# A change to a kernel

A Trainium2 kernel in Tile. Each change is traced through the code before it is run; then its result is given, and at the end why.

## The inputs

From the reference program:

~~~python
D_MODEL = 2048
BATCH = 1
SEQ = 256
DEPTH = 1
CHUNK = 64
Q_BLOCK = 128
ATT_HEADS = 4
ATT_HEAD_DIM = 128
ATT_V_DIM = 2 * ATT_HEAD_DIM
ATT_WIDTH = ATT_HEADS * ATT_V_DIM
ROPE_THETA = 10000.0
CONV_CH = D_MODEL - ATT_WIDTH
CONV_WIDTH = 31
QK_COLS = ATT_HEADS * 2 * ATT_HEAD_DIM
IN_COLS = 2 * QK_COLS + ATT_WIDTH + 2 * CONV_CH
MIX_WIDTH = ATT_WIDTH + CONV_CH
FFN_HIDDEN = int(math.ceil(8 * D_MODEL / 3 / 256) * 256)
EPS = 1e-6
LN_EPS = 1e-5
kernel_name = "hybrid_diffattn_conformerconv_block"
_drawn_inputs = setup_inputs
def setup_inputs(seed: int = 0) -> dict:
    key = jax.random.key(seed)
    ks = jax.random.split(key, 20)
    f32 = jnp.float32
    L = DEPTH
    d = ATT_HEAD_DIM
    nrm = lambda k, shape, s: jax.random.normal(k, shape, f32) * s
    return {
        "x": jax.random.normal(ks[0], (BATCH, SEQ, D_MODEL), f32),
        "norm1_g": 1.0 + nrm(ks[1], (L, D_MODEL), 0.02),
        "w_in": nrm(ks[2], (L, D_MODEL, IN_COLS), D_MODEL ** -0.5),
        "q_norm_g": 1.0 + nrm(ks[3], (L, d), 0.02),
        "k_norm_g": 1.0 + nrm(ks[4], (L, d), 0.02),
        "lambda_q1": nrm(ks[5], (L, d), 0.1),
        "lambda_k1": nrm(ks[6], (L, d), 0.1),
        "lambda_q2": nrm(ks[7], (L, d), 0.1),
        "lambda_k2": nrm(ks[8], (L, d), 0.1),
        "subln_g": 1.0 + nrm(ks[9], (L, ATT_V_DIM), 0.02),
        "conv_w": nrm(ks[10], (L, CONV_WIDTH, 1, CONV_CH), CONV_WIDTH ** -0.5),
        "conv_b": nrm(ks[11], (L, CONV_CH), 0.02),
        "conv_ln_g": 1.0 + nrm(ks[12], (L, CONV_CH), 0.02),
        "conv_ln_b": nrm(ks[13], (L, CONV_CH), 0.02),
        "w_out": nrm(ks[14], (L, MIX_WIDTH, D_MODEL), MIX_WIDTH ** -0.5),
        "norm2_g": 1.0 + nrm(ks[15], (L, D_MODEL), 0.02),
        "w_gate": nrm(ks[16], (L, D_MODEL, FFN_HIDDEN), D_MODEL ** -0.5),
        "w_up": nrm(ks[17], (L, D_MODEL, FFN_HIDDEN), D_MODEL ** -0.5),
        "w_down": nrm(ks[18], (L, FFN_HIDDEN, D_MODEL), FFN_HIDDEN ** -0.5),
    }
def setup_inputs(seed=0):
    import zlib
    import numpy as np
    out = dict(_drawn_inputs(seed))
    spreads = {}
    factors = {'norm1_g': 2.857,
     'q_norm_g': 5.88,
     'k_norm_g': 5.66,
     'lambda_k2': 3.823,
     'subln_g': 5.333,
     'conv_b': 3.369,
     'conv_ln_g': 6.362,
     'conv_ln_b': 7.004,
     'norm2_g': 4.373}
    for name, (base, spread) in spreads.items():
        noise = np.random.default_rng([zlib.crc32(name.encode()), seed]).standard_normal(out[name].shape)
        drawn = base * np.exp(spread * noise) if base else spread * noise
        out[name] = __import__('jax').numpy.asarray(drawn.astype(out[name].dtype))
    for name, factor in factors.items():
        out[name] = (out[name] * factor).astype(out[name].dtype)
    return out
~~~

## The kernel

This version passes the check below. Parts that the changes do not touch are left out, as marked.

~~~python
import math
from collections import deque
from contextlib import ExitStack
import numpy as np
import concourse.bass as bass
import concourse.tile as tile
from concourse import mybir
from concourse.masks import make_identity
from concourse._compat import with_exitstack
F32 = mybir.dt.float32
F32R = mybir.dt.float32r
AF = mybir.ActivationFunctionType
ALU = mybir.AluOpType
AX = mybir.AxisListType
P = 128
D = 2048
S = 256
NM = S // P
CHUNK = 64
H = 4
DH = 128
E = 2 * DH
CC = 1024
NCT = CC // P
W = 31
FF = 5632
KD = D // P
N = 512
LINE = 128
EDGE = 320
EPS = 1e-6
LN_EPS = 1e-5
LAMBDA_INIT = 0.8 - 0.6 * math.exp(0.0)
THETA = 10000.0
MASKED = -1.0e30
ROWS = (("norm1_g", "g1", KD), ("norm2_g", "g2", KD), ("subln_g", "sg", 2),
        ("conv_b", "cb", NCT), ("conv_ln_g", "lg", NCT), ("conv_ln_b", "lb", NCT))
VECS = ("q_norm_g", "k_norm_g", "lambda_q1", "lambda_k1", "lambda_q2", "lambda_k2")
NR = sum(n for _, _, n in ROWS)
AT = {key: sum(n for _, _, n in ROWS[:i]) for i, (_, key, _) in enumerate(ROWS)}
NK = 2
WARM = 17
NARROW = 2
WIDE = 4
XLOADS = {0: range(0, 1), 2: range(1, 2), 4: range(2, 4), 6: range(4, 8), 8: range(8, 12), 10: range(12, 16)}
XSQUARES = 4
XWHOLE = 40
OPENING = 2 * NARROW + WIDE - NARROW + (KD - WIDE) // NK
CONV_TILES = 2
AHEAD = 2
RAW_BUFS = 5
AUX = 4
LAG = (1, 3, 3)
COPY_LAG = 2
HL_BUFS = 3
KTILE_US = 1.335
TAP_US = 0.396
CHAIN_US = 0.127
LO_US = 0.568
FGROUPS = (4, 4, 3)
HK = KD // 2
NS = 4
REST = [k for k in range(KD) if k % HK >= NS]
TWOS = [tuple(REST[i : i + 2]) for i in range(0, len(REST), 2)]
BY_DMA = dict(g=TWOS[:2], u=TWOS[1::2])
ORDER = "sggsggsuusuu"
ORDERS = {0: "gugsgsgsusuu", 1: "gsggsgsuusuu"}
HD = N // P
NDS = (4, 4, 3)
PASS_PAIRS = ((4, 4), (4, 4), (2, 3))
DORDERS = {4: (ORDER, ORDER), 3: ("gguusggsuu", "gsgsgsuuu")}
HD_LAG = 3
DOWN_BY_DMA = {4: (dict(g=(0, 1), u=(1,)),) * 2, 3: (dict(g=(), u=()), dict(g=(0, 1), u=()))}
Q1, Q6, Q7, Q5, Q2, Q4, Q3, QX = range(8)
PRODUCTS = ((Q6, 5, 1), (Q7, 6, 2), (Q5, 4, 3), (Q4, 3, 0), (Q1, 0, 5), (Q2, 1, 6), (Q3, 2, 4))
SUMMED = 4
HI_AHEAD, LO_AHEAD = 3, 2
PAIR_BUFS = 2
SILU_LAG = 1
FIRSTS = [sum(FGROUPS[: g + 1]) for g in range(len(FGROUPS))]
def rope_constants():
    inv = np.float32(THETA) ** (-np.arange(0, DH, 2, dtype=np.float32) / np.float32(DH))
    ang = np.arange(S, dtype=np.float32)[:, None] * inv[None, :].astype(np.float32)
    c, s = np.cos(ang), np.sin(ang)
    return np.ascontiguousarray(
        np.stack([np.concatenate([c, c], -1), np.concatenate([-s, s], -1)], 1).astype(np.float32)
    )
def w_in_columns():
    q, k, v, a, g = (np.arange(1024) + 1024 * i for i in range(5))
    c = CONV_TILES * P
    conv = [part[i : i + c] for i in range(0, CC, c) for part in (g, a)]
    return np.concatenate([*conv, k[:N], q[:N], k[N:], q[N:], v])
@with_exitstack
def tile_block(
    ctx: ExitStack,
    tc: tile.TileContext,
    x, xt, w_in, conv_w, w_out, w_gate, w_up, w_down, gains, vecs, rope, out,
):
    nc = tc.nc
    PSUM = bass.MemoryType.PSUM
    act, dve, pool, pe, sp = nc.scalar, nc.vector, nc.gpsimd, nc.tensor, nc.sync
    const = ctx.enter_context(tc.tile_pool(name="const", bufs=1))
    lhs = ctx.enter_context(tc.tile_pool(name="lhs", bufs=KD // 2))
    wp = ctx.enter_context(tc.tile_pool(name="wp", bufs=4))
    early = ctx.enter_context(tc.tile_pool(name="early", bufs=2))
    prestack, keepstack = ExitStack(), ExitStack()
    ctx.enter_context(tc.tile_pool(name="edge", bufs=1, side="right")).tile([P, EDGE // 4], F32, tag="edge", name="edge")
    keep = keepstack.enter_context(tc.tile_pool(name="keep", bufs=1, side="right"))
    small = keepstack.enter_context(tc.tile_pool(name="small", bufs=4, side="right"))
    pre = prestack.enter_context(tc.tile_pool(name="pre", bufs=2))
    acc_ps = ctx.enter_context(tc.tile_pool(name="acc", bufs=4, space=PSUM))
    aux_ps = ctx.enter_context(tc.tile_pool(name="aux", bufs=AUX, space=PSUM))
    h = [keep.tile([P, D], F32, tag=f"h{m}", name=f"h{m}") for m in range(NM)]
    away = ctx.enter_context(tc.tile_pool(name="away", bufs=1, space=bass.MemoryType.DRAM))
    hd = [away.tile([P, D], F32, tag=f"hd{m}", name=f"hd{m}") for m in range(NM)]
    ident = const.tile([P, P], F32, tag="ident", name="ident")
    make_identity(nc, ident)
    neghalf = const.tile([P, 8], F32, tag="neghalf", name="neghalf")
    pool.memset(neghalf, -0.5)
    def warm_up(n):
        warm = aux_ps.tile([P, N], F32, tag="aux", name="ps_warm")
        for _ in range(n):
            pe.transpose(warm[:, :P], ident, ident)
    warm_up(WARM)
    cols = const.tile([P, NR], F32, tag="cols", name="cols")
    act.dma_start(out=cols, in_=gains)
    act.copy(small.tile([P, 8], F32, tag="rsq", name="first"), neghalf)
    def col(key, k):
        return cols[:, AT[key] + k : AT[key] + k + 1]
    cw = pre.tile([P, LINE * 2], F32, tag="cw", name="cw", bufs=1)[:, : NCT * W].rearrange("p (c w) -> p c w", c=NCT)
    gcs = {}
    neg_lam = const.tile([P, 1], F32, tag="neg_lam", name="neg_lam")
    rt = pre.tile([P, NM, 2, DH], F32, tag="vb", name="rt")
    gb = pre.tile([P, 2, DH], F32, tag="att", name="gb", bufs=4)
    lamv = pre.tile([P, 4, DH], F32, tag="vc", name="lamv")
    def late_loads():
        sp.dma_start(out=cw.rearrange("p c w -> p (c w)"), in_=conv_w)
        for t, v in ((gb, vecs[:2]), (lamv, vecs[2:])):
            sp.dma_start(out=t, in_=v.rearrange("(o v) d -> o v d", o=1).to_broadcast(list(t.shape)))
        for m in range(NM):
            sp.dma_start(out=rt[:, m], in_=rope[m * P : (m + 1) * P])
    def late_constants():
# ... lines 143 to 147 left out
        for i, key in enumerate("qk"):
            for m in range(NM):
                t = pre.tile([P, 2, DH], F32, tag=f"gcs{key}{m}", name=f"gcs{key}{m}", bufs=1)
# ... lines 151 to 154 left out
        lp = pre.tile([P, 2, DH], F32, tag="att", name="lp", bufs=4)
# ... lines 156 to 159 left out
    ls = const.tile([P, 2], F32, tag="ls", name="ls")
    def negative_lambda():
        le = const.tile([P, 2], F32, tag="le", name="le")
        act.activation(le, ls, AF.Exp)
        pool.tensor_tensor(neg_lam, le[:, 1:2], le[:, 0:1], ALU.subtract)
        pool.tensor_scalar(neg_lam, neg_lam, 1.0, -LAMBDA_INIT, ALU.mult, ALU.add)
    def rsqrt_mean(dst, ss, n, eps):
        k = dst.shape[-1]
        t = small.tile([P, 8], F32, tag="rsq", name="rsq")
        pool.tensor_scalar(t[:, :k], ss, 1.0 / n, eps, ALU.mult, ALU.add)
        pool.tensor_tensor(dst, t[:, :k], neghalf[:, :k], ALU.pow)
    halves = {}
    def lhs_pair(pfx, k):
        if k % 2 == 0:
            halves[pfx] = lhs_two(pfx, k)
        return tuple(t[:, k % 2, :] for t in halves[pfx])
    def lhs_two(pfx, k):
        return tuple(lhs.tile([P, 2, S], F32R, tag=f"l{x}", name=f"{pfx}{x}{k}") for x in ("hi", "lo"))
    def split_scaled(pair, src, scale):
        hi, lo = pair
        act.activation(hi, src, AF.Copy, scale=scale)
        dve.scalar_tensor_tensor(lo, src, scale, hi.bitcast(F32), ALU.mult, ALU.subtract)
    running = []
    def start(gen):
        running.append(gen)
    def resume():
        chunks_done[0] += 1
        for g in list(running):
            if next(g, StopIteration) is StopIteration:
                running.remove(g)
    def lag(n):
        for _ in range(n):
            yield
    held = [0]
    def room(n, hold=0):
        while held[0] + n > AUX:
            yield
        held[0] += hold
    side = []
    credit = [0.0]
    turn = [0]
    def spend(us):
        credit[0] -= us
    def run_side():
        credit[0] = min(credit[0] + KTILE_US, KTILE_US)
        while side and credit[0] > 0:
            side_step()
    def side_step():
        two = side[:2]
        turn[0] += 1
        q = two[turn[0] % len(two)]
        spend(TAP_US if len(two) > 1 else TAP_US + CHAIN_US)
        q.popleft()()
        if not q:
            side.remove(q)
    chunks = []
    before = {}
    def block(w, cols, ks, xs, done=None, bkey=None, first=True, last=True, spare=False, cuts=()):
        ks = list(ks)
        cols = [(cols, N)] if isinstance(cols, int) else cols
# ... lines 220 to 231 left out
    def load_chunk(c):
        view = lambda t: t.rearrange("p (k n) -> p k n", n=c["width"])[:, : c["nk"]]
        c["view"] = view
        if c.get("spare_raw"):
            c["raw"] = view(early.tile([P, 4 * N], F32, tag="wb", name="raw")[:, : NK * N])
        else:
            c["raw"] = view(wp.tile([P, NK * N], F32, tag="raw", name="raw", bufs=RAW_BUFS))
        o = 0
        rows = c["w"].rearrange("(k p) n -> p k n", p=P)
        for col, n in c["cols"]:
            sp.dma_start(out=c["raw"][:, :, o : o + n], in_=rows[:, c["rows"], col : col + n])
            o += n
    def round_chunk(c):
        c["hi"] = c["view"](wp.tile([P, NK * N], F32R, tag="whi", name="whi", bufs=HL_BUFS))
        act.copy(c["hi"], c["raw"])
        if c["by_dma"]:
            c["lo"] = c["view"](wp.tile([P, NK * N], F32R, tag="wlo", name="wlo", bufs=HL_BUFS))
            act.activation(c["lo"], c["raw"], AF.Copy, scale=-1.0)
            pool.dma_start(out=c["lo"], in_=c["raw"].bitcast(F32R), accum_op=ALU.add)
    def split_chunk(c):
        if not c["by_dma"]:
            c["lo"] = c["view"](wp.tile([P, NK * N], F32R, tag="wlo", name="wlo", bufs=HL_BUFS))
            dve.tensor_tensor(c["lo"], c["raw"], c["hi"].bitcast(F32), ALU.subtract)
            spend(LO_US * c["nk"] * c["width"] / N)
    def operand(xs, k):
        while (pair := xs(k)) is None:
            while side:
                side_step()
            resume()
        return pair
    accs = {}
    def multiply(c):
        hi, lo = c["hi"], c["lo"]
        key = c["bkey"]
        if c["first"]:
            if c["spare"]:
                while held[0] + NM > AUX:
                    resume()
                held[0] += NM
                accs[key] = [aux_ps.tile([P, N], F32, tag="aux", name="acc") for _ in range(NM)]
            else:
                accs[key] = [acc_ps.tile([P, N], F32, tag="acc", name="acc") for _ in range(NM)]
# ... lines 274 to 276 left out
        def first_half(m, j):
            ms = slice(m * P, (m + 1) * P)
            xhi, xlo = operand(c["xs"], c["k0"] + j)
            pe.matmul(ps[m], xhi[:, ms], hi[:, j, :], start=c["first"] and j == 0, stop=False)
            pe.matmul(ps[m], xlo[:, ms], hi[:, j, :], start=False, stop=False)
        def second_half(m, j):
            ms = slice(m * P, (m + 1) * P)
            xhi, _ = operand(c["xs"], c["k0"] + j)
            pe.matmul(ps[m], xhi[:, ms], lo[:, j, :], start=False, stop=c["last"] and j == nk - 1)
        if c is chunks[-1]:
            for m in range(NM):
                for half in (first_half, second_half):
                    for j in range(nk):
                        half(m, j)
        else:
            for j in range(nk):
                for m in range(NM):
                    first_half(m, j)
            resume()
            run_side()
            for m in range(NM):
                for j in range(nk):
                    second_half(m, j)
        resume()
        run_side()
        if c["done"]:
            start(c["done"](ps))
    def multiply_wide(c):
# ... lines 305 to 307 left out
        for ps, ms, cs in outs:
            pe.matmul(ps, xhi[:, ms], c["hi"][:, 0, cs], start=False, stop=False)
            pe.matmul(ps, xlo[:, ms], c["hi"][:, 0, cs], start=False, stop=False)
        resume()
        run_side()
        for ps, ms, cs in outs:
            pe.matmul(ps, xhi[:, ms], c["lo"][:, 0, cs], start=False, stop=False)
        resume()
        run_side()
    def run_chunks():
        n = len(chunks)
        i = j = 0
        pairs = [k for k in range(n) if chunks[k].get("kind") == "s"]
        raws = [k for k in range(n) if chunks[k].get("kind") != "s" and not chunks[k].get("spare_raw")]
        loaded, split = set(), set()
        def load(k):
            if k not in loaded:
                loaded.add(k)
                if k in before:
                    before[k]()
                chunks[k]["load" if chunks[k].get("kind") != "s" else "fetch"](chunks[k])
        def split_next():
            chunks[j]["split"](chunks[j])
            split.add(j)
        ahead = [[k for k in which if k >= pairs[2]] for which in (raws, pairs)]
        place = [{k: a for a, k in enumerate(which)} for which in (raws, pairs)]
        def freed(side, t):
            which, bufs = ((raws, RAW_BUFS), (pairs, PAIR_BUFS))[side]
            if not ahead[side] or pairs[2] - 1 not in loaded:
                return None
            k = which[place[side][ahead[side][0]] - bufs]
            return k if k in split and (t >= k or not chunks[k]["by_dma"]) else None
        def load_freed(t):
            while True:
                ready = [(k, side) for side in range(2) if (k := freed(side, t)) is not None]
                if not ready:
                    return
                load(ahead[min(ready)[1]].pop(0))
        for t in range(n):
            hi_lead, lo_lead = lead(t)
            while j < min(i, t + 1 + lo_lead):
                split_next()
                j += 1
            load_freed(t)
            while i < min(n, t + 1 + hi_lead):
                load(i)
                for which in ahead:
                    if i in which:
                        which.remove(i)
                chunks[i]["round"](chunks[i])
                i += 1
                if hi_lead == lo_lead:
                    split_next()
                    j += 1
            while j < min(n, t + 1 + lo_lead):
                split_next()
                j += 1
            load_freed(t)
            chunks[t]["multiply"](chunks[t])
            if chunks[t].get("prompt") and chunks[t]["done"]:
                resume()
        while running:
            resume()
    xT = {}
    rstd1s = const.tile([P, NM], F32, tag="rstd1", name="rstd1")
    rstd1 = [rstd1s[:, m : m + 1] for m in range(NM)]
    eps1s = const.tile([P, NM], F32, tag="eps1", name="eps1")
    eps1 = [eps1s[:, m : m + 1] for m in range(NM)]
    def square_sum(src, accum, **kw):
        junk = keep.tile([P, N], F32, tag="junk", name="junk")
        act.activation(junk[:, : src.shape[-1]], src, AF.Square, accum_out=accum, **kw)
    qkT = {key: pre.tile([P, 2 * H, S], F32, tag=f"{key}T", name=f"{key}T", bufs=1) for key in "qk"}
    def x_load(ks):
        half = qkT["qk"[ks[0] // 8]]
        sp.dma_start(out=half[:, ks[0] % 8 : ks[-1] % 8 + 1, :], in_=xt[:, ks[0] : ks[-1] + 1, :])
    def x_split(ks):
        for k in ks:
            xT[k] = lhs_pair("x", k)
            split_scaled(xT[k], qkT["qk"[k // 8]][:, k % 8, :], col("g1", k))
    def x_square(n):
        part = lambda i: qkT["qk"[i // 2]][:, i % 2 * XSQUARES : (i % 2 + 1) * XSQUARES, :]
        act.activation(part(n), part(n), AF.Square)
        if n:
            dve.tensor_tensor(part(0), part(0), part(n), ALU.add)
    def x_norm():
        for n in range(KD // XSQUARES):
            while len(xT) < (n + 1) * XSQUARES:
                yield
            x_square(n)
# ... lines 397 to 402 left out
        ps = aux_ps.tile([P, N], F32, tag="aux", name="ps_n")
        for m in range(NM):
            pe.matmul(ps[:, m : m + 1], sq[:, 0, m * P : (m + 1) * P], neghalf[:, :1], start=True, stop=True)
        yield
        ss = small.tile([P, NM], F32, tag="ss1", name="ss1")
        act.copy(ss, ps[:, :NM])
        act.activation(small.tile([P, 8], F32, tag="first", name="first"), neghalf, AF.Sigmoid)
        rsqrt_mean(rstd1s, ss, -D / 2, EPS)
        pool.tensor_scalar(eps1s, ss, -2.0 * EPS / D, EPS * EPS, ALU.mult, ALU.add)
        yield
        normed.append(True)
    normed = []
    chunks_done = [0]
    NB = N // P
    HN = N // 2
    UP = NB * (S + W - 1)
    upad = [pre.tile([P, -(-UP // LINE) * LINE], F32, tag=f"upad{b}", name=f"upad{b}", bufs=1)[:, :UP].rearrange(
# ... lines 420 to 422 left out
    y = pre.tile([P, NCT, S], F32, tag="y", name="y", bufs=1)
    def glu_done(c0, nct, ps):
        w = nct * P
        while not normed:
            yield
        yield
        sig = []
        for m in range(NM):
            sig.append(pre.tile([P, HN], F32, tag="p1", name="sig"))
# ... lines 432 to 434 left out
        for m in range(NM):
            u = pre.tile([P, HN], F32, tag="wt", name="u", bufs=4)
# ... lines 437 to 443 left out
        pt = aux_ps.tile([P, 2, S], F32, tag="aux", name="ps_u")
# ... lines 445 to 454 left out
    def tap(k, ct):
        src = upad[ct // NB][:, ct % NB, k : k + S]
        wk = cw[:, ct, k : k + 1]
        dve.scalar_tensor_tensor(y[:, ct, :], src, wk, y[:, ct, :], ALU.mult, ALU.add)
        if k == W - 1:
            tapped[ct // NB] += 1
            if tapped[ct // NB] == NB:
                start(conv_back(ct // NB))
    tapped = [0, 0]
    ytok = {}
    stats = [small.tile([P, 2, dve.BN_STATS_DIM], F32, tag=f"stats{m}", name=f"stats{m}", bufs=1) for m in range(NM)]
    mixc = {}
    mixa = {}
    def conv_back(b):
# ... lines 469 to 471 left out
        for m in range(NM):
            pt = aux_ps.tile([P, N], F32, tag="aux", name="ps_y")
# ... lines 474 to 489 left out
        act.activation(small.tile([P, 8], F32, tag="rsq", name="first"), neghalf, AF.Silu)
        mv = small.tile([P, NM, 2], F32, tag="mv", name="mv")
        for m in range(NM):
            dve.bn_aggr(mv[:, m, :], stats[m].rearrange("p a b -> p (a b)"))
        lnr = small.tile([P, NM], F32, tag="lnr", name="lnr")
        rsqrt_mean(lnr, mv[:, :, 1], 1.0, LN_EPS)
        lnb = small.tile([P, NM], F32, tag="lnb", name="lnb")
# ... lines 497 to 504 left out
        for b in range(2):
            for t in range(NB // 2):
                yield from room(1)
                pt = aux_ps.tile([P, 2, S], F32, tag="aux", name="ps_ln")
# ... lines 509 to 512 left out
                for j in range(2):
                    ct = b * NB + 2 * t + j
                    z = pre.tile([P, S], F32, tag="p1", name="z")
                    act.activation(z, pt[:, j, :], AF.Silu, bias=col("lb", ct), scale=col("lg", ct))
                    hi = keep.tile([P, S], F32R, tag="mchi", name=f"mchi{ct}", bufs=NCT)
                    lo = keep.tile([P, S], F32R, tag="mclo", name=f"mclo{ct}", bufs=NCT)
# ... lines 519 to 523 left out
    v_sb = [pre.tile([P, H * E], F32, tag=f"v{m}", name=f"v{m}", bufs=1) for m in range(NM)]
# ... lines 525 to 538 left out
    def qk_rows(key, b, m, ps):
        G = N // DH
        spend(1.65)
        ss = small.tile([P, G], F32, tag="ssq", name="ssq")
        for j in range(G):
            square_sum(ps[:, j * DH : (j + 1) * DH], ss[:, j : j + 1], scale=DH ** -0.5)
        f = small.tile([P, G], F32, tag="f" + key, name="f" + key, bufs=4)
# ... lines 546 to 550 left out
        t1 = pre.tile([P, G, DH], F32, tag="vb", name="t1")
        t2 = pre.tile([P, G, DH], F32, tag="vc", name="t2")
        tab = gcs[key, m]
        hd = DH // 2
        raw = ps.rearrange("p (g d) -> p g d", g=G)
# ... lines 556 to 566 left out
        pt = aux_ps.tile([P, G, P], F32, tag="aux", name="ps_qk")
# ... lines 568 to 575 left out
    eps_s = small.tile([P, H, NM], F32, tag="eps_s", name="eps_s", bufs=1)
    def attend_scores(hd):
# ... lines 578 to 580 left out
        for m in range(NM):
            L = (m + 1) * P
            sc = aux_ps.tile([P, 2, S], F32, tag="aux", name="ps_s")
# ... lines 584 to 590 left out
        for m in range(NM):
            L = (m + 1) * P
            sc = scs[m]
            dve.memset(sc[:CHUNK, :, L - CHUNK : L], MASKED)
            nmx = small.tile([P, 2], F32, tag="nmx", name="nmx")
# ... lines 596 to 602 left out
        for m in range(NM):
            L = (m + 1) * P
            pr = pre.tile([P, 2, S], F32, tag="pr", name="pr", bufs=4)
            sm = small.tile([P, 2], F32, tag="sm", name="sm")
# ... lines 607 to 614 left out
        for m in range(NM):
            L = (m + 1) * P
            r = small.tile([P, 1], F32, tag="r", name="r")
            c = small.tile([P, 1], F32, tag="a1", name="c")
            dve.reciprocal(r, sms[m][:, 1:2])
            dve.scalar_tensor_tensor(c, sms[m][:, 0:1], neg_lam, r, ALU.mult, ALU.mult)
            wt = pre.tile([P, S], F32, tag="wt", name="wt", bufs=4)
# ... lines 622 to 628 left out
        pt = aux_ps.tile([P, 3, P], F32, tag="aux", name="ps_wt")
# ... lines 630 to 635 left out
    def v_done(b, ps):
        yield
        for m in range(NM):
            act.activation(v_sb[m][:, b * N : (b + 1) * N], ps[m], AF.Copy, scale=rstd1[m])
        yield
        for hd in (2 * b, 2 * b + 1):
            start(attend_values(hd))
            yield
    def attend_values(hd):
        while hd not in wTs:
# ... lines 646 to 649 left out
        o = aux_ps.tile([P, NM, E], F32, tag="aux", name="ps_o")
# ... lines 651 to 655 left out
        ss = small.tile([P, NM], F32, tag="sso", name="sso")
        for m in range(NM):
            square_sum(o[:, m, :], ss[:, m : m + 1], scale=E ** -0.5)
        r = small.tile([P, NM], F32, tag="ro", name="ro")
# ... lines 660 to 662 left out
        for m in range(NM):
            at_ = pre.tile([P, E], F32, tag="att", name="att", bufs=4)
# ... lines 665 to 669 left out
        pt = aux_ps.tile([P, 2, S], F32, tag="aux", name="ps_at")
# ... lines 671 to 673 left out
        for e in range(2):
            mixa[2 * hd + e] = lhs_pair("a", 2 * hd + e) if hd >= 2 else tuple(
                keep.tile([P, S], F32R, tag=t, name=t, bufs=4) for t in ("mahi", "malo"))
            act.activation(mixa[2 * hd + e][0], pt[:, e, :], AF.Copy, scale=col("sg", e))
        for e in range(2):
            hi, lo = mixa[2 * hd + e]
            dve.scalar_tensor_tensor(lo, pt[:, e, :], col("sg", e), hi.bitcast(F32), ALU.mult, ALU.subtract)
        spend(-0.9)
    ss2 = [const.tile([P, 4], F32, tag=f"ss2_{m}", name=f"ss2_{m}") for m in range(NM)]
    rstd2s = const.tile([P, NM], F32, tag="rstd2", name="rstd2")
    rstd2 = [rstd2s[:, m : m + 1] for m in range(NM)]
    def h_squares(n, cs):
        for m in range(NM):
            square_sum(h[m][:, cs], ss2[m][:, n : n + 1])
            pool.dma_start(out=hd[m][:, cs], in_=h[m][:, cs])
    def out_done(n, ps):
        if not n:
            prestack.close()
            ffn["pool"] = fp = ctx.enter_context(tc.tile_pool(name="ffn", bufs=1))
            ffn["rows"] = fp.tile([P, 2, NS, S], F32, tag="wh", name="hn", bufs=2)
            for t in ("chi", "clo"):
                ffn[t] = fp.tile([P, len(REST), S], F32R, tag=t, name=t)
# ... lines 696 to 700 left out
        if n == D // N - 1:
            h_squares(n, cs)
            yield
            ss = small.tile([P, NM], F32, tag="ssh", name="ssh")
# ... lines 705 to 709 left out
        for t in range(0, N // P, 2):
            k = n * (N // P) + t
            yield from room(1)
            pt = aux_ps.tile([P, 2, S], F32, tag="aux", name="ps_h")
# ... lines 714 to 716 left out
            if k % HK < NS:
                rows = ffn["rows"][:, k // HK, k % HK : k % HK + 2, :]
                for i in range(2):
                    act.activation(rows[:, i, :], pt[:, i, :], AF.Copy, scale=col("g2", k + i))
            else:
                a = REST.index(k)
                hi, lo = (ffn[x][:, a : a + 2, :] for x in ("chi", "clo"))
                for i in range(2):
                    act.activation(hi[:, i, :], pt[:, i, :], AF.Copy, scale=col("g2", k + i))
                for i in range(2):
                    dve.scalar_tensor_tensor(lo[:, i, :], pt[:, i, :], col("g2", k + i), hi[:, i, :].bitcast(F32),
                                             ALU.mult, ALU.subtract)
                    plain[k + i] = (hi[:, i, :], lo[:, i, :])
            yield
        if n < D // N - 1:
            h_squares(n, cs)
        if n == HK * P // N:
            yield
            start(make_forms())
        if n == D // N - 1:
            yield
            yield
            keepstack.close()
            ffn["late"] = ctx.enter_context(tc.tile_pool(name="late", bufs=1, side="right"))
    ffn = {}
    plain = {}
    actT = {}
    def transposed(j, aa):
        last = j + 1 in FIRSTS and NDS[group_of(j)[0]] < HD
        b = j - group_of(j)[1]
        for t in range(N // P // 2):
            pool_, tag = (acc_ps, "acc") if last else (aux_ps, "aux")
            pt = pool_.tile([P, 2, S], F32, tag=tag, name="ps_a")
# ... lines 750 to 755 left out
            if b < 2 and 2 * t < nd:
                if not b and not t:
                    raw_act[g] = ffn["late"].tile([P, 2, nd, S], F32, tag="draw", name="raw_act")
                end = min(2 * t + 2, nd)
                act.copy(raw_act[g][:, b, 2 * t : end, :], pt[:, : end - 2 * t])
                if 2 * t + 2 <= PASS_PAIRS[g][0]:
                    yield from lag(3 if last else 6)
                if b and end == nd:
                    start(make_down_forms(g))
                if 2 * t + 2 <= PASS_PAIRS[g][0]:
                    continue
            hi, lo = lhs_two("a", j * (N // P) + 2 * t)
            act.copy(hi, pt)
            yield from lag(1 if last else 2)
            dve.tensor_tensor(lo, pt, hi.bitcast(F32), ALU.subtract)
            for i in range(2):
                actT[j * (N // P) + 2 * t + i] = (hi[:, i, :], lo[:, i, :])
            yield from lag(1 if last else 3 if closing(j) else 4)
    def closing(j):
        return j + 1 in FIRSTS and NDS[group_of(j)[0]] == HD
    def group_of(j):
        j0 = 0
        for g, nb in enumerate(FGROUPS):
            if j < j0 + nb:
                return g, j0
            j0 += nb
    raw_act = {}
    down_forms = {}
    def make_down_forms(g):
        nd = NDS[g]
        gap = lambda: lag(5 if FGROUPS[g] == 4 else 2)
        raw = raw_act.pop(g)
        a11, a21 = (raw[:, 0, :, m * P : (m + 1) * P] for m in range(NM))
        a12, a22 = (raw[:, 1, :, m * P : (m + 1) * P] for m in range(NM))
        one = lambda tag, dt, name: lhs.tile([P, 4, P], dt, tag=tag, name=name)[:, :nd]
        hi = [one("lhi", F32R, "dhi") for _ in range(4)]
        lo = [one("llo", F32R, "dlo") for _ in range(4)]
        f4, f5, f6, f2 = (one(t, F32, "dsums") for t in ("lhi", "lhi", "llo", "llo"))
        act.copy(hi[0], a11)
        dve.scalar_tensor_tensor(f4, a21, -1.0, a22, ALU.mult, ALU.subtract)
        yield from gap()
        act.copy(hi[1], a12)
        dve.scalar_tensor_tensor(f5, f4, -1.0, a11, ALU.mult, ALU.subtract)
        yield from gap()
        act.activation(hi[2], a22, AF.Copy, scale=-1.0)
        dve.tensor_tensor(f6, a11, a21, ALU.subtract)
        yield from gap()
        hs = ffn["late"].tile([P, 2, nd, P], F32R, tag="dhs", name="dhs")
        for i, f in ((0, f4), (1, f5)):
            act.copy(hs[:, i], f)
        dve.tensor_tensor(f2, a12, f5, ALU.subtract)
        yield from gap()
        act.copy(hi[3], f2)
        for i, a in ((0, a11), (1, a12)):
            dve.tensor_tensor(lo[i], a, hi[i].bitcast(F32), ALU.subtract)
            yield from gap()
        dve.scalar_tensor_tensor(lo[2], a22, -1.0, hi[2].bitcast(F32), ALU.mult, ALU.subtract)
        yield from gap()
        dve.tensor_tensor(lo[3], f2, hi[3].bitcast(F32), ALU.subtract)
        yield from gap()
        ls = ffn["late"].tile([P, 4, nd, P], F32R, tag="draw", name="dls")
        act.copy(ls[:, 3], f6)
        for i, (f, h) in enumerate(((f4, hs[:, 0]), (f5, hs[:, 1]), (f6, ls[:, 3]))):
            dve.tensor_tensor(ls[:, i], f, h.bitcast(F32), ALU.subtract)
            if i:
                yield from gap()
        down_forms[g] = {f: (hi[i], lo[i]) for i, f in enumerate((0, 1, 3, 2))}
        down_forms[g].update({4: (hs[:, 0], ls[:, 0]), 5: (hs[:, 1], ls[:, 1]), 6: (ls[:, 3], ls[:, 2])})
    forms = {}
    def make_forms():
        fp = ffn["pool"]
        rows = ffn["rows"]
        a11, a21 = (rows[:, 0, :, m * P : (m + 1) * P] for m in range(NM))
        a12, a22 = (rows[:, 1, :, m * P : (m + 1) * P] for m in range(NM))
        fhi = fp.tile([P, 7, NS, P], F32R, tag="fhi", name="fhi")
        flo = fp.tile([P, 7, NS, P], F32R, tag="flo", name="flo")
        f = fp.tile([P, 7, NS, P], F32, tag="wh", name="sums", bufs=2)
        dve.scalar_tensor_tensor(f[:, 4], a21, -1.0, a22, ALU.mult, ALU.subtract)
        dve.scalar_tensor_tensor(f[:, 5], f[:, 4], -1.0, a11, ALU.mult, ALU.subtract)
        act.copy(fhi[:, 0], a11)
        act.copy(fhi[:, 1], a12)
        act.activation(fhi[:, 3], a22, AF.Copy, scale=-1.0)
        yield
        dve.tensor_tensor(f[:, 6], a11, a21, ALU.subtract)
        dve.tensor_tensor(f[:, 2], a12, f[:, 5], ALU.subtract)
        yield
        act.copy(fhi[:, 4:7], f[:, 4:7])
        act.copy(fhi[:, 2], f[:, 2])
        for i, a in ((0, a11), (1, a12)):
            dve.tensor_tensor(flo[:, i], a, fhi[:, i].bitcast(F32), ALU.subtract)
        yield
        dve.scalar_tensor_tensor(flo[:, 3], a22, -1.0, fhi[:, 3].bitcast(F32), ALU.mult, ALU.subtract)
        dve.tensor_tensor(flo[:, 2], f[:, 2], fhi[:, 2].bitcast(F32), ALU.subtract)
        yield
        dve.tensor_tensor(flo[:, 4:7], f[:, 4:7], fhi[:, 4:7].bitcast(F32), ALU.subtract)
        forms.update(pair={f: (fhi[:, f], flo[:, f]) for f in range(7)})
    def load_pair(c):
        c["b"] = early.tile([P, 4, N], F32, tag="wb", name="wb")
        for i, kind in enumerate("ug"):
            w, col = c["from"][kind]
            sp.dma_start(out=c["b"][:, 2 * i : 2 * i + 2, :],
                         in_=w.rearrange("(k p) n -> p k n", p=P)[:, c["rows"], col : col + N])
    def round_pair(c):
        fp = ffn["pool"]
        while "pair" not in forms or "late" not in ffn:
            resume()
        b = c["b"]
        c["rounded"] = True
        c["hi"] = fp.tile([P, 7, N], F32R, tag="wh", name="wh", bufs=2)
        act.copy(c["hi"][:, SUMMED:], b[:, 1:])
        if "t" not in c:
            first_sums(c, dve)
    def first_sums(c, engine):
        b = c["b"]
        c["t"] = t = ffn["pool"].tile([P, 4, N], F32, tag="wt", name="wt")
        engine.tensor_tensor(t[:, 2:4], b[:, 1:3], b[:, 0:1].to_broadcast([P, 2, N]), ALU.subtract)
    def last_sums(c, engine):
        b, t = c["b"], c["t"]
        yield engine.tensor_tensor(t[:, 1], b[:, 1], t[:, 3], ALU.add)
        yield engine.tensor_tensor(t[:, 0], t[:, 1], b[:, 3], ALU.subtract)
    def sums_aside():
        pairs = [c for c in chunks if c.get("kind") == "s"]
        n = next((n for n, c in enumerate(pairs) if not c.get("rounded")), None)
        if n and "b" in pairs[n] and "lo" in pairs[n - 1]:
            c = pairs[n]
            first_sums(c, pool)
            c["summed"] = len(list(last_sums(c, pool)))
    def split_pair(c):
        hi, b, t = c["hi"], c["b"], c["t"]
        lob = ffn["late"].tile([P, 7 - SUMMED, N], F32R, tag="wlb", name="wlb", bufs=2)
        lot = ffn["late"].tile([P, SUMMED, N], F32R, tag="wlt", name="wlt", bufs=2)
        sums = iter(()) if c.get("summed") else last_sums(c, dve)
        def rest(lo, raw, h):
            dve.tensor_tensor(lo, raw, h.bitcast(F32), ALU.subtract)
        act.copy(hi[:, 2:SUMMED], t[:, 2:])
        rest(lob[:, :1], b[:, 1:2], hi[:, SUMMED : SUMMED + 1])
        next(sums, None)
        rest(lob[:, 1:], b[:, 2:], hi[:, SUMMED + 1 :])
        next(sums, None)
        act.copy(hi[:, :2], t[:, :2])
        rest(lot[:, 2:], t[:, 2:], hi[:, 2:SUMMED])
        rest(lot[:, :2], t[:, :2], hi[:, :2])
        c["lo"] = [lot[:, i] for i in range(SUMMED)] + [lob[:, i] for i in range(7 - SUMMED)]
    def sum_bank(c, i):
        sums = c["sums"]
        if i not in sums:
            tag, pool_ = ("acc", acc_ps) if (i < 4) != c["swap"] else ("aux", aux_ps)
            sums[i] = pool_.tile([P, N], F32, tag=tag, name=f"q{i}")
        return sums[i]
    def multiply_pair(c):
        while (fs := c["pairs"]()) is None or len(plain) < len(REST):
            resume()
        for n, (q, f, w) in enumerate(PRODUCTS):
            hi, lo = (x[:, c["p"], :] for x in fs[f])
            ps = sum_bank(c, q)
            first, last = c["first"].get(q), c["last"].get(q)
            pe.matmul(ps, hi, c["hi"][:, w], start=bool(first), stop=False)
            pe.matmul(ps, lo, c["hi"][:, w], start=False, stop=False)
            pe.matmul(ps, hi, c["lo"][w], start=False, stop=bool(last))
            if n in (1, 3, 5):
                resume()
        resume()
        if c["done"]:
            start(c["done"](c["sums"]))
    def multiply_two(c):
        hi, lo = c["hi"], c["lo"]
        qs = (Q3, QX) if c["kind"] == "u" else (Q2, Q4)
        xs = []
        for k in c["ks"]:
            while (x := c["plain"](k)) is None:
                resume()
            xs.append(x)
        def first_half(m):
            ms = slice(m * P, (m + 1) * P)
            ps = sum_bank(c, qs[m])
            pe.matmul(ps, xs[i][0][:, ms], hi[:, i, :], start=i == 0 and bool(c["first"].get(qs[m])), stop=False)
            pe.matmul(ps, xs[i][1][:, ms], hi[:, i, :], start=False, stop=False)
        def second_half(m):
            ms = slice(m * P, (m + 1) * P)
            for i in range(2):
                pe.matmul(sum_bank(c, qs[m]), xs[i][0][:, ms], lo[:, i, :], start=False,
                          stop=i == 1 and bool(c["last"].get(qs[m])))
        if c is chunks[-1]:
            for i in range(2):
# ... lines 940 to 942 left out
            for a in range(0, N, N // 2):
                cs = slice(a, a + N // 2)
                ps = acc_ps.tile([P, N], F32, tag="acc", name=f"qe{a}")[:, : N // 2]
# ... lines 946 to 949 left out
                for i in range(2):
                    pe.matmul(ps, xs[i][0][:, P:], lo[:, i, cs], start=False, stop=i == 1)
                c["sums"]["ends"].append(ps)
        else:
            for i in range(2):
                for m in range(NM):
                    first_half(m)
            resume()
            for m in range(NM):
                second_half(m)
        resume()
        if c["done"]:
            start(c["done"](c["sums"]))
    def fast_block(order, pairs, twos, sources, operands, half, whole, by_dma=dict(g=(), u=()), swap=False):
        units, sums = [], {}
        left = dict(s=list(pairs), g=list(twos), u=list(twos))
        for kind in order:
            what = left[kind].pop(0)
            c = dict(kind=kind, sums=sums, swap=swap, done=None, first={}, last={}, rows=what["rows"], **operands)
            if kind == "s":
                c.update(p=what["p"], fetch=load_pair, by_dma=False, round=round_pair, split=split_pair, multiply=multiply_pair,
                         uses=[q for q, _, _ in PRODUCTS])
                c["from"] = sources
            else:
                w, col = sources[kind]
                c.update(ks=what["ks"], w=w, nk=2, width=N, cols=[(col, N)], by_dma=what["k"] in by_dma[kind],
                         load=load_chunk, round=round_chunk, split=split_chunk, multiply=multiply_two,
                         uses=(Q3, QX) if kind == "u" else (Q2, Q4))
            units.append(c)
        assert not any(left.values())
        for q in range(8):
            users = [c for c in units if q in c["uses"]]
            users[0]["first"][q] = users[-1]["last"][q] = True
        [c for c in units if c["kind"] != "u"][-1]["done"] = half
        units[-1].update(done=whole, prompt=True)
        chunks.extend(units)
    def gate_up_block(j):
        fast_block(ORDERS.get(j, ORDER), [dict(p=p, rows=slice(p, p + HK + 1, HK)) for p in range(NS)],
                   [dict(ks=ks, rows=slice(ks[0], ks[1] + 1, ks[1] - ks[0]), k=ks) for ks in TWOS],
                   dict(g=(w_gate, j * N), u=(w_up, j * N)),
                   dict(pairs=lambda: forms.get("pair"), plain=plain.get),
                   products_done, lambda sums: block_done(j, sums),
                   BY_DMA if j > 1 and j not in FIRSTS else dict(g=(), u=BY_DMA["u"] if j else ()), swap=not j)
    def down_pass(g, j0, nb):
        k0 = j0 * HD
        for i, order in enumerate(DORDERS[nb]):
            nd = PASS_PAIRS[g][i]
            ks = [k for k in range(nb * HD) if k >= 2 * HD or k % HD >= nd]
            twos = [dict(ks=(k0 + a, k0 + b), rows=slice(k0 + a, k0 + b + 1, b - a), k=i)
                    for i, (a, b) in enumerate(zip(ks[::2], ks[1::2]))]
            n = 2 * i
            end = {}
            fast_block(order, [dict(p=p, rows=slice(k0 + p, k0 + p + HD + 1, HD)) for p in range(nd)], twos,
                       dict(g=(w_down, n * N), u=(w_down, (n + 1) * N)),
                       dict(pairs=lambda: down_forms.get(g), plain=actT.get),
                       lambda sums, n=n, end=end: down_half(g, n, sums, end),
                       lambda sums, n=n, end=end: down_whole(g, n, sums, end), DOWN_BY_DMA[nb][i])
    halfway = {}
    def bank_sums(q):
        w1, u2, u3, w4 = (ffn["late"].tile([P, N], F32, tag=f"sum{i}", name=f"sum{i}") for i in range(4))
        act.copy(w1, q[Q1])
        yield
        dve.tensor_tensor(u2, q[Q6], w1, ALU.add)
        dve.tensor_tensor(w1, q[Q2], w1, ALU.add)
        dve.tensor_tensor(u3, q[Q7], u2, ALU.add)
        dve.tensor_tensor(u2, q[Q5], u2, ALU.add)
        dve.tensor_tensor(w4, q[Q5], u3, ALU.add)
        dve.tensor_tensor(u3, q[Q4], u3, ALU.add)
        sums_aside()
        return (w1, u3), (u2, w4)
    def products_done(q):
        g, u = yield from bank_sums(q)
        halfway.update(u=u)
        yield from lag(SILU_LAG)
        for m, t in enumerate(g):
            act.activation(t, t, AF.Silu, scale=rstd2[m])
            act.activation(t, t, AF.Copy, scale=rstd2[m])
        halfway.update(g=g)
    def block_done(j, q):
        while "u" not in halfway:
            yield
        u = halfway.pop("u")
        for m, i in enumerate((Q3, QX)):
            dve.tensor_tensor(u[m], q[i], u[m], ALU.add)
        while "g" not in halfway:
            yield
        g = halfway.pop("g")
        for m in range(NM):
            dve.tensor_tensor(u[m], u[m], g[m], ALU.mult)
        yield from lag(6 if closing(j) else 4)
        yield from transposed(j, u)
    hend = []
    def at_end(g, n):
        return g == len(FGROUPS) - 1 and n + 2 == D // N
    def fetch_end():
        t = ffn["pool"].tile([P, 7, NS, P], F32, tag="fhi", name="hend")
        t = t.rearrange("p a b c -> p (a b c)")
        for m in range(NM):
            hend.append(t[:, m * 2 * N : (m + 1) * 2 * N])
        for a in range(0, 2 * N, N):
            for m in range(NM):
                sp.dma_start(out=hend[m][:, a : a + N], in_=hd[m][:, D - 2 * N + a : D - N + a])
    def down_half(g, n, q, end):
        gs, us = yield from bank_sums(q)
        if not at_end(g, n):
            end.update(us=us)
            yield from lag(HD_LAG)
        for m in range(NM):
            cs = slice(n * N, (n + 1) * N)
            if not at_end(g, n):
                pool.dma_start(out=hd[m][:, cs], in_=gs[m], accum_op=ALU.add)
            else:
# ... lines 1062 to 1068 left out
    def down_whole(g, n, q, end):
        while "us" not in end:
            yield
        us = end["us"]
        for m, i in enumerate((Q3, QX)):
            if not at_end(g, n):
                dve.tensor_tensor(us[m], q[i], us[m], ALU.add)
                continue
            w = N // 2
            for a in range(0, N, w):
                hs = hend[m][:, N + a : N + a + w]
                dve.tensor_tensor(hs, hs, q["ends"][a // w] if m else q[i][:, a : a + w], ALU.add)
                (act if m and a else sp).dma_start(
                    out=out[m * P : (m + 1) * P, (n + 1) * N + a : (n + 1) * N + a + w], in_=hs)
        if not at_end(g, n):
# ... lines 1084 to 1110 left out
    for ks, first, last in ((range(0, 4), True, False), (range(4, 8), False, False), (range(8, 16), False, True)):
# ... lines 1112 to 1123 left out
    def last_row_but_one(q):
        yield
        dve.tensor_tensor(hend[1][:, N:], hend[1][:, N:], q[QX], ALU.add)
# ... lines 1127 to 1132 left out
    def opening(i):
        def begin():
            if i in XLOADS:
                x_load(XLOADS[i])
            x_split([k for k in chunks[i]["ks"] if k not in xT])
            if not i:
                start(x_norm())
            if i == OPENING - 1:
                start(late_constants())
        return begin
    def x_whole():
        for m in range(NM):
            for a in range(0, D, D // 2):
                sp.dma_start(out=h[m][:, a : a + D // 2], in_=x[m * P : (m + 1) * P, a : a + D // 2])
    for i in range(OPENING):
        before[i] = opening(i)
    before[XWHOLE] = x_whole
    run_chunks()
_FLAT = {"x": (S, D), "xt": None, "w_in": (D, 5120), "conv_w": (W, CC), "w_out": (D, D), "w_gate": (D, FF),
         "w_up": (D, FF), "w_down": (FF, D)}
def kernel(**inputs):
# ... lines 1154 to 1164 left out
    for name, a in given.items():
        a = np.ascontiguousarray(a)
        arrays[f"in_{name}_dram"] = a
        args.append(nc.dram_tensor(f"in_{name}_dram", a.shape, mybir.dt.from_np(a.dtype), kind="ExternalInput").ap())
    args.append(nc.dram_tensor("out_0_dram", (S, D), F32, kind="ExternalOutput").ap())
# ... lines 1170 to 1174 left out
~~~

## The check

Each version is built for the chip and then run in the instruction-level simulator with its race detector on. The run must end, and the outputs must be finite and agree with the reference within bounds. A version can fail by a data race, a semaphore race, a deadlock, NaN or inf, wrong values, a read of memory that it has not written, or a refusal by the build. The simulator fills memory that was never written with NaN and refuses most reads of bytes that still belong to an earlier tile. Tile gives a tile its slot at its first write; tiles of one tag take their slots in the order in which the code first writes them, while other ready work may be reordered; a deadlock over slots is found when the kernel is built.

## Change 1, to the kernel above

~~~diff
--- before.py
+++ after.py
@@ -64,7 +64,7 @@
 TWOS = [tuple(REST[i : i + 2]) for i in range(0, len(REST), 2)]
 BY_DMA = dict(g=TWOS[:2], u=TWOS[1::2])
 ORDER = "sggsggsuusuu"
-ORDERS = {0: "gugsgsgsusuu", 1: "gsggsgsuusuu"}
+ORDERS = {0: "gugusgsgssuu", 1: "gsggsgsuusuu"}
 HD = N // P
 NDS = (4, 4, 3)
 PASS_PAIRS = ((4, 4), (4, 4), (2, 3))
@@ -76,6 +76,7 @@
 SUMMED = 4
 HI_AHEAD, LO_AHEAD = 3, 2
 PAIR_BUFS = 2
+PAIRS_AHEAD = 5
 SILU_LAG = 1
 FIRSTS = [sum(FGROUPS[: g + 1]) for g in range(len(FGROUPS))]
 def rope_constants():
@@ -319,7 +320,8 @@
         i = j = 0
         pairs = [k for k in range(n) if chunks[k].get("kind") == "s"]
         raws = [k for k in range(n) if chunks[k].get("kind") != "s" and not chunks[k].get("spare_raw")]
-        loaded, split = set(), set()
+        loaded, split, unfinished = set(), set(), []
+        first = min(k for k in range(n) if "kind" in chunks[k])
         def load(k):
             if k not in loaded:
                 loaded.add(k)
@@ -329,6 +331,8 @@
         def split_next():
             chunks[j]["split"](chunks[j])
             split.add(j)
+            if chunks[j].get("kind") == "s":
+                unfinished.append(chunks[j])
         ahead = [[k for k in which if k >= pairs[2]] for which in (raws, pairs)]
         place = [{k: a for a, k in enumerate(which)} for which in (raws, pairs)]
         def freed(side, t):
@@ -337,6 +341,9 @@
                 return None
             k = which[place[side][ahead[side][0]] - bufs]
             return k if k in split and (t >= k or not chunks[k]["by_dma"]) else None
+        def finish():
+            while unfinished:
+                finish_pair(unfinished.pop(0))
         def load_freed(t):
             while True:
                 ready = [(k, side) for side in range(2) if (k := freed(side, t)) is not None]
@@ -354,6 +361,8 @@
                 for which in ahead:
                     if i in which:
                         which.remove(i)
+                if chunks[i].get("kind") == "s":
+                    finish()
                 chunks[i]["round"](chunks[i])
                 i += 1
                 if hi_lead == lo_lead:
@@ -362,7 +371,11 @@
             while j < min(n, t + 1 + lo_lead):
                 split_next()
                 j += 1
+            finish()
             load_freed(t)
+            if t == first - PAIRS_AHEAD:
+                for k in pairs[:PAIR_BUFS]:
+                    load(k)
             chunks[t]["multiply"](chunks[t])
             if chunks[t].get("prompt") and chunks[t]["done"]:
                 resume()
@@ -734,10 +747,8 @@
             yield
             start(make_forms())
         if n == D // N - 1:
-            yield
-            yield
             keepstack.close()
-            ffn["late"] = ctx.enter_context(tc.tile_pool(name="late", bufs=1, side="right"))
+            ffn["late"] = ctx.enter_context(tc.tile_pool(name="late", bufs=1, side="right", reuse_waits="tile"))
     ffn = {}
     plain = {}
     actT = {}
@@ -857,7 +868,7 @@
                          in_=w.rearrange("(k p) n -> p k n", p=P)[:, c["rows"], col : col + N])
     def round_pair(c):
         fp = ffn["pool"]
-        while "pair" not in forms or "late" not in ffn:
+        while "pair" not in forms:
             resume()
         b = c["b"]
         c["rounded"] = True
@@ -876,26 +887,32 @@
     def sums_aside():
         pairs = [c for c in chunks if c.get("kind") == "s"]
         n = next((n for n, c in enumerate(pairs) if not c.get("rounded")), None)
-        if n and "b" in pairs[n] and "lo" in pairs[n - 1]:
+        if n and "b" in pairs[n] and "finished" in pairs[n - 1]:
             c = pairs[n]
             first_sums(c, pool)
             c["summed"] = len(list(last_sums(c, pool)))
     def split_pair(c):
+        while "late" not in ffn:
+            resume()
         hi, b, t = c["hi"], c["b"], c["t"]
         lob = ffn["late"].tile([P, 7 - SUMMED, N], F32R, tag="wlb", name="wlb", bufs=2)
         lot = ffn["late"].tile([P, SUMMED, N], F32R, tag="wlt", name="wlt", bufs=2)
         sums = iter(()) if c.get("summed") else last_sums(c, dve)
-        def rest(lo, raw, h):
-            dve.tensor_tensor(lo, raw, h.bitcast(F32), ALU.subtract)
         act.copy(hi[:, 2:SUMMED], t[:, 2:])
         rest(lob[:, :1], b[:, 1:2], hi[:, SUMMED : SUMMED + 1])
         next(sums, None)
         rest(lob[:, 1:], b[:, 2:], hi[:, SUMMED + 1 :])
         next(sums, None)
-        act.copy(hi[:, :2], t[:, :2])
         rest(lot[:, 2:], t[:, 2:], hi[:, 2:SUMMED])
-        rest(lot[:, :2], t[:, :2], hi[:, :2])
+        c["lot"] = lot
         c["lo"] = [lot[:, i] for i in range(SUMMED)] + [lob[:, i] for i in range(7 - SUMMED)]
+    def finish_pair(c):
+        hi, t = c["hi"][:, :2], c["t"][:, :2]
+        act.copy(hi, t)
+        rest(c["lot"][:, :2], t, hi)
+        c["finished"] = True
+    def rest(lo, raw, h):
+        dve.tensor_tensor(lo, raw, h.bitcast(F32), ALU.subtract)
     def sum_bank(c, i):
         sums = c["sums"]
         if i not in sums:
@@ -989,7 +1006,8 @@
                    dict(g=(w_gate, j * N), u=(w_up, j * N)),
                    dict(pairs=lambda: forms.get("pair"), plain=plain.get),
                    products_done, lambda sums: block_done(j, sums),
-                   BY_DMA if j > 1 and j not in FIRSTS else dict(g=(), u=BY_DMA["u"] if j else ()), swap=not j)
+                   BY_DMA if j > 1 and j not in FIRSTS else dict(g=(), u=BY_DMA["u"]) if j else
+                   dict(g=TWOS[2:], u=TWOS[2:3]), swap=not j)
     def down_pass(g, j0, nb):
         k0 = j0 * HD
         for i, order in enumerate(DORDERS[nb]):
@@ -1010,10 +1028,10 @@
         act.copy(w1, q[Q1])
         yield
         dve.tensor_tensor(u2, q[Q6], w1, ALU.add)
+        dve.tensor_tensor(u3, q[Q7], u2, ALU.add)
         dve.tensor_tensor(w1, q[Q2], w1, ALU.add)
-        dve.tensor_tensor(u3, q[Q7], u2, ALU.add)
+        dve.tensor_tensor(w4, q[Q5], u3, ALU.add)
         dve.tensor_tensor(u2, q[Q5], u2, ALU.add)
-        dve.tensor_tensor(w4, q[Q5], u3, ALU.add)
         dve.tensor_tensor(u3, q[Q4], u3, ALU.add)
         sums_aside()
         return (w1, u3), (u2, w4)
~~~

### Trace

1. The diff, hunk by hunk:
   - `ORDERS[0]` becomes `"gugusgsgssuu"`.
   - New constant `PAIRS_AHEAD = 5`.
   - `run_chunks` gains `unfinished`, `first`, `finish()` and an early load of `pairs[:PAIR_BUFS]` (tag `wb`).
   - `out_done` drops two `yield`s before `keepstack.close()`. Pool `late` gains `reuse_waits="tile"`.
   - `round_pair` no longer waits for `late`; `split_pair` now does.
   - `sums_aside` tests `"finished"` where it tested `"lo"`.
   - `split_pair` hands the last copy and subtraction (`hi[:, :2]`, `lot[:, :2]`) to `finish_pair`. `rest` moves outward.
   - Block 0 takes `by_dma` for `TWOS[2:]` (g) and `TWOS[2:3]` (u), touching tags `raw` and `wlo`.
   - `bank_sums` reorders its DVE adds.

2. Does the new order fit the lists? `REST` is 4..7 and 12..15, so `TWOS` has 4 entries. The string holds g at 0, 2, 5, 7; u at 1, 3, 10, 11; s at 4, 6, 8, 9. That is four of each, so `assert not any(left.values())` holds. The last non-u unit is 9, as before. Q2 and Q4 start at unit 0, Q3 and QX at unit 1, and Q1, Q6, Q7, Q5 at unit 4. Each has its own tile, and the Trainium skill's PSUM page says a `first_mm` matmul clears bits over a whole bank. A `[P, N]` F32 tile fills exactly one 2 KiB bank, so one group's start cannot clear another's.

3. Operands for the new order: unit 3 (u) uses ks (6, 7), which unit 2 already obtained. Unit 4 waits for `len(plain) == len(REST)` by `resume()`. Units 5 and 7 then have (12, 13) and (14, 15). Nothing is read before it is in `plain`.

4. Can a pair be multiplied before its deferred half is written? `lot[:, :2]` and `hi[:, :2]` are written only by `finish_pair`. `split_next` appends each s chunk to `unfinished`. Taking leads 3 and 2 (`lead` itself is not printed): pair 4 is rounded at t=1, split at the head of t=2, and finished at that trip's `finish()`. Its multiply is at t=4. For any leads, `j` passes t before `finish()`, and `finish()` precedes `chunks[t]["multiply"]`. The write always comes first in program order, and Tile adds the waits.

5. Tag `wt` has one buffer. Could pair 9's sums be written into it before pair 8's last reads are emitted? At t=6, `i` is 9; the head loop runs to `min(9, 9)` and splits 8. Round of 9 is then reached, and `finish()` runs first, emitting 8's copy and subtraction. Only then does `first_sums` take `wt`. The `sums_aside` path takes `wt` for pair n only if pair n-1 is `"finished"`, the same guarantee. With the old `"lo"` test it could have come too early; the diff changed it.

6. Tag `wh` has two buffers, and pairs 6 and 9 are only three apart. At t=6 `act.copy(c["hi"][:, SUMMED:], ...)` for 9 wants the slot of pair 6, whose multiply is emitted later in the same trip. Is that a cycle? Multiply 6 needs `hi`/`lo` of 6, finished at t=4; its sum banks, all opened by unit 4; and unit 5 ahead of it on PE, whose operands were rounded at t=2. None needs pair 9's hi. No cycle follows.

7. Tags `wlb`/`wlt`: split of 9 is at t=7, after multiply 6 was emitted, so two buffers serve. Tag `wb`: pair 8 reuses 4's buffer and 9 reuses 6's. All reads of `b` are in `round_pair` and `split_pair`: both `next(sums, None)` calls happen before it ends, and `finish_pair` reads only `hi`, `t`, `lot`. Thus `k in split` still means that the reads of `b` have been emitted.

8. The early load: at t = first-5 pairs 0 and 1 are loaded in ascending order, and `loaded` prevents a second load. `wb` is shared with `spare_raw` chunks. Would one be loaded after the pairs and wait on a pair's split? Which chunks are `spare_raw` lies in left-out lines, so this remains unsettled. If an earlier non-FFN chunk carries `kind`, `first` shrinks and the preload is merely skipped.

9. `by_dma` in block 0: units 5, 7, 10 allocate `wlo` when rounded. First writes run 0, 1, 2, 3, 5, 7, 10, 11. Unit 5 at t=2 takes 1's slot, 7 at t=4 takes 2's, 10 at t=7 takes 3's, 11 at t=9 takes 5's. Every earlier holder's multiply is already emitted. The accumulate is issued from `pool`; the Trainium skill's DMA page ties accumulation to the GpSimd queue, so it is legal. `split_chunk` skips these. `freed` demands `t >= k` for them. The conditional expression parses as intended: j=1 keeps `dict(g=(), u=BY_DMA["u"])`.

10. Removed yields and `late`: after the final loop `yield` of `out_done(3)`, is `keep` or `small` still to be used? `h_squares(3)` and `ssh` precede it. `out_done(2)` began a whole block earlier and runs before it in `running`. `make_forms` uses `ffn["pool"]` only. No later printed allocation uses the closed pools.

11. Does anything use `late` before it exists? Pair rounding uses `ffn["pool"]` only. `split_pair` spins on `resume()`, called from `run_chunks` and not inside a generator. `bank_sums` starts after unit 9, long after the first split. `reuse_waits="tile"` is a builder argument; by its name it narrows waits to overlapping tiles, and every old access has been emitted by then.

12. `bank_sums` values. Before: w1=Q2+Q1, u3=Q4+Q7+Q6+Q1, u2=Q5+Q6+Q1, w4=Q5+Q7+Q6+Q1. New order: u2=Q6+w1 reads the old w1; u3=Q7+u2 reads u2 before Q5; w1 then gets Q2; w4=Q5+u3 precedes u3's Q4; u2 gets Q5 last. The four results are identical. Each add has one PSUM input, which is legal on VectorE.

13. Names: `rest` and `finish_pair` are defined in the enclosing function before `run_chunks()` is called at the end. `rest` bitcasts its third argument, and `hi = c["hi"][:, :2]` is F32R as before. No tile grows.

14. Weighing: no traced place yields a fault. The riskiest new access is the multiply's read of `lot[:, :2]` and `hi[:, :2]`, closed by `finish()` before `multiply`, with `finish()` before an s round protecting `wt`. What remains open is the unseen placement of `spare_raw` chunks and the new pool argument. The forecast is that the version will pass.

Verdict before the run: it passes the check (chance of passing: 79 in 100).

### Result

The version passed the check. It also gave the right result on a Trainium2 chip.

## Why change 1 passed

A near version deadlocked:

~~~text
DeadlockException: Deadlock detected!
Tile wt_3538 (needed by I-3539, InstTensorTensor from kernel.py::878) is waiting for a slot of tag 'wt' (without tag= or offset=, a tile's tag is its name) of pool 'ffn' (bufs=1); all of that tag's slots are held by wt_3511.
Tile wb_3573 (needed by I-3574, InstDMACopy from kernel.py::863) is waiting for a slot of tag 'wb' (without tag= or offset=, a tile's tag is its name) of pool 'early' (bufs=2); all of that tag's slots are held by wb_3479, wb_3533.
If the tiles on a line above must be live at the same time, raise bufs= for their tag or give some of them another tag.
  line 1184, in kernel: with tile.TileContext(nc) as tc, tc.manual_schedule():
~~~

From that version to this one:

~~~diff
--- before.py
+++ after.py
@@ -342,4 +342,7 @@
             k = which[place[side][ahead[side][0]] - bufs]
             return k if k in split and (t >= k or not chunks[k]["by_dma"]) else None
+        def finish():
+            while unfinished:
+                finish_pair(unfinished.pop(0))
         def load_freed(t):
             while True:
@@ -359,4 +362,6 @@
                     if i in which:
                         which.remove(i)
+                if chunks[i].get("kind") == "s":
+                    finish()
                 chunks[i]["round"](chunks[i])
                 i += 1
@@ -367,6 +372,5 @@
                 split_next()
                 j += 1
-            while unfinished:
-                finish_pair(unfinished.pop(0))
+            finish()
             load_freed(t)
             if t == first - PAIRS_AHEAD:
~~~

The tight spot is tag `wt` of pool `ffn`: one slot. `first_sums` of the next pair takes it while the previous pair's `t[:, :2]` still has two reads to come, now moved into `finish_pair`: `act.copy(hi, t)` and `rest(c["lot"][:, :2], t, hi)`. The new `"gugusgsgssuu"` puts two `s` units side by side, at 8 and 9. With leads 3 and 2 (`lead` is not printed), unit 8 is split at the head of trip 6 and unit 9 rounded in the same trip. The line that holds it is `finish()` before `chunks[i]["round"](chunks[i])`.

The near version finished only after the rounding loop and the second split loop. Its message has `wt_3538`, needed by an `InstTensorTensor`, waiting while `wt_3511` holds the only slot. That fits `first_sums` written ahead of the reads that would release the slot. The waiting `wb_3573` likely follows, since the `b` buffers also await work behind it. Which two pairs are meant is not named; 8 and 9 are likely.

The rule, one slot per buffer with first writes of a tag in code order, comes from the check's description and the message. In the kernel before the change `split_pair` itself made both reads, so a split pair left none behind. The near version gave no program for a chip; the changed version also ran right on one.

The trace in hindsight. Step 5 decided it: it asked about `wt` with one buffer, placed units 8 and 9 in trip 6, and closed on `finish()` before the round, exactly what the near version lacked.

One side remark there is false: "With the old `"lo"` test it could have come too early". On the printed path, with `late` open, no `resume()` runs between setting `c["lo"]` and `finish_pair`, so `sums_aside` cannot step in; the `"finished"` test is a guard.

Two smaller remarks are also too strong. Step 7 says that all reads of `b` are in `round_pair` and `split_pair`, but `sums_aside` reads `b` as well, through `first_sums` and `last_sums`; it does so only for a pair not yet rounded, so the step's conclusion stands. Step 8 says that a smaller `first` merely skips the preload, but with `first` at 5 or more the pairs would be loaded earlier instead.

The slot and trip counts of steps 4, 6, 7 and 9 recount correctly for leads 3 and 2, which rest on the unprinted `lead`. Step 8's `spare_raw` doubt and step 11's guess about `reuse_waits="tile"` are settled by the result only as far as this version passing.

To carry over. Under `tc.manual_schedule()`, when the last reads of a single-buffer tile are moved into a deferred step, check for every order string, adjacent units above all, that the step is written before the next first write of that tag.
